# A change to a kernel

A Trainium2 kernel in Tile. Each change is traced through the code before it is run; then its result is given, and at the end why.

## The inputs

From the reference program:

~~~python
D_MODEL = 1024
BATCH = 1
SEQ = 128
DEPTH = 1
DEC_BATCH = 1
DEC_SEQ = 1024
PAST_LEN = 128
GRID_W = 64
MLA_HEADS = 8
Q_LORA = 384
KV_LORA = 256
QK_NOPE = 64
QK_ROPE = 32
V_DIM = 64
QK_SCALE = (QK_NOPE + QK_ROPE) ** -0.5
QBLK = 128
ROPE_BASE = 10000.0
HG_HEADS = 8
HG_DK = 64
HG_DV = 64
CHUNK = 16
D_FF = 2816
EPS = 1e-6
N_MOD = 9
MLA_W = MLA_HEADS * V_DIM
HG_KW = HG_HEADS * HG_DK
HG_W = HG_HEADS * HG_DV
IN_SPLITS = (Q_LORA, KV_LORA, QK_ROPE, HG_KW, HG_KW, HG_KW, HG_W, HG_W, D_MODEL, D_MODEL)
D_IN = Q_LORA + KV_LORA + QK_ROPE + 3 * HG_KW + 2 * HG_W + 2 * D_MODEL
kernel_name = "hybrid_mla_hgrn2_prefix_dit_step"
_drawn_inputs = setup_inputs
def setup_inputs(seed: int = 0) -> dict:
    key = jax.random.key(seed)
    ks = list(jax.random.split(key, 32))
    D = D_MODEL
    def nrm(shape, s=1.0):
        return s * jax.random.normal(ks.pop(), shape, jnp.float32)
    def gain(shape):
        return 1.0 + nrm(shape, 0.1)
    return {
        "x_prompt": nrm((BATCH, SEQ, D)),
        "x_sample": nrm((DEC_BATCH, DEC_SEQ, D)),
        "cache_ckv": nrm((DEC_BATCH, DEPTH, PAST_LEN, KV_LORA)),
        "cache_krope": nrm((DEC_BATCH, DEPTH, PAST_LEN, QK_ROPE)),
        "state_hgrn": nrm((DEC_BATCH, DEPTH, 2, HG_HEADS, HG_DK, HG_DV), 0.5),
        "c": nrm((DEC_BATCH, D)),
        "c_ctx": nrm((D,)),
        "w_ada": nrm((DEPTH, D, N_MOD * D), 0.5 * D ** -0.5),
        "b_ada": nrm((DEPTH, N_MOD * D), 0.01),
        "norm_g": gain((DEPTH, 3, D)),
        "ffn1_w1": nrm((DEPTH, D, D_FF), D ** -0.5),
        "ffn1_w3": nrm((DEPTH, D, D_FF), D ** -0.5),
        "ffn1_w2": nrm((DEPTH, D_FF, D), D_FF ** -0.5),
        "ffn2_w1": nrm((DEPTH, D, D_FF), D ** -0.5),
        "ffn2_w3": nrm((DEPTH, D, D_FF), D ** -0.5),
        "ffn2_w2": nrm((DEPTH, D_FF, D), D_FF ** -0.5),
        "w_in": nrm((DEPTH, D, D_IN), D ** -0.5),
        "q_norm_g": gain((DEPTH, Q_LORA)),
        "w_qb": nrm((DEPTH, Q_LORA, MLA_HEADS * (QK_NOPE + QK_ROPE)), Q_LORA ** -0.5),
        "kv_norm_g": gain((DEPTH, KV_LORA)),
        "w_kvb": nrm((DEPTH, KV_LORA, MLA_HEADS * (QK_NOPE + V_DIM)), KV_LORA ** -0.5),
        "w_up_attn": nrm((DEPTH, MLA_W, D), MLA_W ** -0.5),
        "hg_gamma": nrm((2, DEPTH + 1, HG_KW), 0.5),
        "hg_norm_g": gain((DEPTH, HG_DV)),
        "w_up_rec": nrm((DEPTH, HG_W, D), HG_W ** -0.5),
        "w_out": nrm((DEPTH, D, D), D ** -0.5),
        "final_g": gain((D,)),
    }
def setup_inputs(seed=0):
    import zlib
    import numpy as np
    out = dict(_drawn_inputs(seed))
    spreads = {}
    factors = {'cache_ckv': 8.0,
     'cache_krope': 8.0,
     'state_hgrn': 8.0,
     'b_ada': 2.716,
     'q_norm_g': 8.0,
     'w_qb': 2.747,
     'hg_norm_g': 5.551}
    for name, (base, spread) in spreads.items():
        noise = np.random.default_rng([zlib.crc32(name.encode()), seed]).standard_normal(out[name].shape)
        drawn = base * np.exp(spread * noise) if base else spread * noise
        out[name] = __import__('jax').numpy.asarray(drawn.astype(out[name].dtype))
    for name, factor in factors.items():
        out[name] = (out[name] * factor).astype(out[name].dtype)
    return out
~~~

## The kernel

This version passes the check below. Parts that the changes do not touch are left out, as marked.

~~~python
from contextlib import ExitStack
from functools import partial
from itertools import chain
import concourse.bass as bass
import concourse.tile as tile
from concourse import mybir
from concourse.bass import ts
F32 = mybir.dt.float32
F32R = mybir.dt.float32r
BF16 = mybir.dt.bfloat16
U8 = mybir.dt.uint8
AF = mybir.ActivationFunctionType
ALU = mybir.AluOpType
AX = mybir.AxisListType
PSUM = bass.MemoryType.PSUM
DRAM = bass.MemoryType.DRAM
P = 128
D = 1024
KT = D // P
TL = 1024
TC = 128
T = TL + TC
TW = T + 8
CW = 384
NCH = T // CW
FF = 2816
NF = FF // P
ORDER = (2, 0, 1)
FINAL = (768, 1152), (0, 512), (512, 768)
G = 32
H = 8
# ... lines 32 to 35 left out
QW = T // 4
QUARTERS = [(q * QW, (q + 1) * QW) for q in range(4)]
QS = 3, 0, 1, 2
QORDER = [QUARTERS[q] for q in QS]
PAIRS = (3, 0), (1, 2)
PLAIN = 4, 3
PRODUCTS = (1, 6, 7, 5, 2, 4, 3)
GROUPS = (3, 2), (7, 3), (13, 3)
# ... lines 44 to 47 left out
    lo, hi = span(c)
# ... lines 49 to 72 left out
class Trunk:
    def __init__(self, tc, a, o):
        self.tc, self.nc, self.a, self.o = tc, tc.nc, a, o
    def run(self):
        self.part, self.mode, self.chunks, self.bg = {}, "ffn1", ORDER, iter(())
        nc, tc, a = self.nc, self.tc, self.a
        with ExitStack() as st:
            self.cp = st.enter_context(tc.tile_pool(name="cp", bufs=1))
            self.wp = st.enter_context(tc.tile_pool(name="wp", bufs=1))
            self.tp = st.enter_context(tc.tile_pool(name="tp", bufs=27))
            self.dp = st.enter_context(tc.tile_pool(name="dp", bufs=1, space=DRAM))
            self.consts()
            self.xs = self.dp.tile([KT, P, T], F32, name="xs")
            self.modt = self.cp.tile([P, 9, KT, 2], F32, name="modt")
            self.gs = self.cp.tile([P, 3, KT, 2], F32, name="gs")
            with ExitStack() as s1:
                self.ffn_pools(s1)
                self.start()
                self.ffn_fast(0, 2, 1)
            self.mode = "mix"
            self.mixer()
            with ExitStack() as s1:
                self.mode = "ffn2"
                self.ffn_pools(s1)
# ... lines 97 to 148 stand in the diff
        return self.tp.tile([P, TW], dt, tag="T", name=name)
    def consts(self):
        nc, cp, a = self.nc, self.cp, self.a
        self.cc = cp.tile([P, KT, 2], F32, name="cc")
        nc.sync.dma_start(self.cc, a["cc"])
        self.vec = cp.tile([P, 126], F32, name="vec")
        nc.sync.dma_start(self.vec, a["vecs"])
        self.ident = cp.tile([P, P], F32, name="ident")
        nc.sync.dma_start(self.ident, a["ident"])
        self.ones = cp.tile([P, P], F32, name="ones")
        nc.vector.memset(self.ones, 1.0 / D)
        self.epst = cp.tile([P, 1], F32, name="epst")
        nc.vector.memset(self.epst, EPS)
        self.bada = self.vec[:, 0:72].rearrange("p (m k) -> p m k", m=9)
        self.ng = self.vec[:, 72:96].rearrange("p (m k) -> p m k", m=3)
# ... lines 164 to 183 left out
    def ffn_pools(self, st):
        tc = self.tc
        self.st = "st", 1
        self.nt, self.hfb = (("hf", 3), 3) if self.mode == "ffn1" else (("sl", 4), 3)
        self.fp = st.enter_context(tc.tile_pool(name="fp", bufs=1, reuse_waits="tile"))
        self.pp = st.enter_context(tc.tile_pool(name="pp", bufs=1, space=PSUM, reuse_waits="tile"))
    def hl(self, raw, shape, eng=None, pin=lambda i: i, home=None):
        if home == "half":
            wh, wl = [[self.half(n, F32R)[:, : D // 2] for _ in range(2)] for n in ("wxh", "wxl")]
            for v in range(2):
                src = raw[:, 0, ts(v, D // 2)]
                self.nc.scalar.copy(wh[v], src)
                self.nc.gpsimd.tensor_sub(wl[v], src, wh[v])
            return wh, wl
        if home == "pieces":
            wh, wl = [self.wp.tile(shape, F32R, tag=t, bufs=3, name=t) for t in ("wh", "wl")]
            for v in range(2):
                k = slice(4 * v, 4 * v + 4)
                self.nc.scalar.copy(wh[:, k], raw[:, k])
                self.nc.vector.tensor_sub(wl[:, k], raw[:, k], wh[:, k])
            return wh, wl
        if home == "low":
            wh, wl = [self.wp.tile(shape, F32R, tag=t, bufs=3, name=t) for t in ("wh", "wl")]
            self.nc.scalar.copy(wh, raw)
            n = shape[1] // 2
            for v in range(2):
                k = ts(v, n)
                self.nc.vector.tensor_sub(wl[:, k], raw[:, k], wh[:, k])
            return wh, wl
        if home:
            wh, wl = [home(n)[:, :D].rearrange("p (o d) -> p o d", o=1) for n in ("wxh", "wxl")]
        else:
            wh = self.wp.tile(shape, F32R, tag="wh", bufs=3, name="wh")
            wl = self.wp.tile(shape, F32R, tag="wl", bufs=3, name="wl")
        pin(self.nc.scalar.copy(wh, raw))
        pin((eng or self.nc.gpsimd).tensor_sub(wl, raw, wh))
        return wh, wl
    def load_w(self, src, kt, m, pin=lambda i: i, home=None):
# ... lines 222 to 258 stand in the diff
        acc = small("adac")[:, : 32 * len(ms)].rearrange("p (m h k s) -> p m h k s", m=len(ms), h=2, k=KT)
        junk = small("junk").bitcast(BF16)[:, :HD]
        w2 = w2("wada")
        ws = [w2[:, :HD], w2[:, HD : 2 * HD]]
        units = [(h, i, k) for h in range(2) for i in range(len(ms)) for k in range(KT)]
        def load(n):
            h, i, k = units[n]
            nc.sync.dma_start(ws[n % 2], a["w_aT"][ms[i] - 2, k, :, ts(h, HD)])
        cs = None
        for n, (h, i, k) in enumerate(units):
            if not i and not k:
                cs = [cb() if cb else self.half("cb")[:, :HD] for _ in range(2)]
                row = [self.half("row")[:, :HD] for _ in range(2)] if cb else cs
                for s in range(2):
                    nc.sync.dma_start(row[s], a["cr"][s : s + 1, ts(h, HD)].to_broadcast([P, HD]))
                if not n:
                    load(0)
# ... lines 276 to 287 left out
            if h and k == KT - 1:
                nc.vector.tensor_add(acc[:, i, 0], acc[:, i, 0], acc[:, i, 1])
                b = self.bada[:, ms[i]].unsqueeze(2).to_broadcast([P, KT, 2])
                nc.vector.tensor_tensor(self.modt[:, ms[i]], acc[:, i, 0], b, ALU.add)
                self.ada_end(ms[i])
            yield
    def ada_end(self, m):
        nc = self.nc
        if m in (2, 8):
            nc.vector.tensor_scalar(self.modt[:, m], self.modt[:, m], 0.5, None, ALU.mult)
        if m % 3 == 1:
            nc.vector.scalar_tensor_tensor(
                self.gs[:, m // 3],
                self.modt[:, m],
                1.0,
                self.ng[:, m // 3].unsqueeze(2).to_broadcast([P, KT, 2]),
                ALU.add,
                ALU.mult,
            )
# ... lines 307 to 318 stand in the diff
        nc = self.nc
        n = QW if self.mode == "ffn2" else CW
        if w > n:
            t = self.half("rt")[:, :w]
        else:
            t = self.fp.tile([P, n], F32, tag="hf", bufs=self.hfb, name="rt")[:, :w]
        nc.scalar.activation(r, ps, AF.Ln, bias=self.epst)
        nc.scalar.activation(r, r, AF.Exp, scale=-0.5)
        nc.vector.scalar_tensor_tensor(t, ps, EPS, r, ALU.add, ALU.mult)
        nc.vector.scalar_tensor_tensor(t, t, -0.5, r, ALU.mult, ALU.mult)
        nc.vector.scalar_tensor_tensor(r if out is None else out, t, 1.5, r, ALU.add, ALU.mult)
    def stat(self, c, k):
        nc = self.nc
        lo, hi = span(c)
        cs, n = slice(lo, hi), hi - lo
        sq = self.fp.tile([P, n], F32, tag="hf", bufs=self.hfb, name="sq")
        nc.scalar.activation(sq, self.x[k][:, cs], AF.Square)
        if k == 0:
            self.part[c] = self.bank("up", "acc", n)
            nc.vector.tensor_copy(self.part[c], sq)
        else:
            acc = self.part[c]
            nc.vector.tensor_add(self.rs[:, cs] if k == KT - 1 else acc, acc, sq)
    def norm(self, c, i):
        nc = self.nc
        lo, hi = span(c)
        cs = slice(lo, hi)
        rs = self.rs[:, cs]
        if self.mode != "mix":
            rs = self.bank("ps1", "rsp", hi - lo)
        last = self.mode == "mix"
# ... lines 350 to 355 left out
        for k in range(KT):
            t = self.fp.tile([P, hi - lo], F32, tag=self.nt[0], bufs=self.nt[1], name="xn")
            if last:
                for a, b, s in segs(c):
                    v, th, tl = t[:, a - lo : b - lo], self.xh[k][:, a:b], self.xl[k][:, a:b]
                    g, sh = self.gs[:, i, k, s : s + 1], self.modt[:, 3 * i, k, s : s + 1]
# ... lines 362 to 364 left out
                    nc.vector.scalar_tensor_tensor(tl, v, sh, th, ALU.add, ALU.subtract)
                yield
                continue
            nc.vector.tensor_mul(t, self.x[k][:, cs], rs)
            for a, b, s in segs(c):
                v = t[:, a - lo : b - lo]
                g, sh = self.gs[:, i, k, s : s + 1], self.modt[:, 3 * i, k, s : s + 1]
                nc.scalar.activation(v, v, AF.Identity, scale=g, bias=sh)
            if i == 2:
                q, r, j = self.place(c)
                nc.sync.dma_start(self.hd[r, k % 4][:, 2 * (k // 4) + j], t)
                th, tl = [v[:, k % 4] for v in self.B[q][k // 4]]
            else:
                th, tl = self.xh[k][:, cs], self.xl[k][:, cs]
            nc.scalar.copy(th, t)
            nc.gpsimd.tensor_sub(tl, t, th)
            yield
    def place(self, c):
# ... lines 383 to 404 stand in the diff
        lo, hi = span(c)
        ps = self.pp.tile([P, hi - lo], F32, tag=self.st[0], bufs=self.st[1], name="nps")
        rs = self.rs[:, lo:hi]
        self.nc.tensor.matmul(ps, self.ones, rs, start=True, stop=True)
        self.rstd(rs, ps, hi - lo, out)
    def split(self, q, k, pin):
        nc = self.nc
        for lo, hi, s in segs(QUARTERS[q]):
            g = self.gs[:, 0, k, s : s + 1]
            xv = self.x[k][:, lo:hi]
            hv, lv = [t[:, k % 4, lo - q * QW : hi - q * QW] for t in self.B[q][k // 4]]
            pin(nc.scalar.activation(hv, xv, AF.Identity, scale=g))
            pin(nc.vector.scalar_tensor_tensor(lv, xv, g, hv, ALU.mult, ALU.subtract))
    def mm3(self, ps, terms, start=True, stop=True, pin=lambda i: i):
        nc = self.nc
        n = len(terms)
        for i, (wh, wl, xh, xl) in enumerate(terms):
            pin(nc.tensor.matmul(ps, wh, xh, start=start and i == 0, stop=False))
            pin(nc.tensor.matmul(ps, wh, xl, start=False, stop=False))
            pin(nc.tensor.matmul(ps, wl, xh, start=False, stop=stop and i == n - 1))
    def dense(self, w, c, tag, bufs, m=P):
# ... lines 426 to 431 left out
    def dense_g(self, w, c, tag, bufs, m=P):
        wh, wl = w
        ps = self.pp.tile([m, CW], F32, tag=tag, bufs=bufs, name=tag)
        cs = slice(c * CW, (c + 1) * CW)
# ... lines 436 to 440 left out
    def down(self, ws, hs, gm, c, m, tag="dn", bufs=3):
        nc = self.nc
        lo, hi = span(c)
        cs = slice(lo, hi)
        ps = self.pp.tile([P, hi - lo], F32, tag=tag, bufs=bufs, name=tag)
# ... lines 446 to 455 left out
    def down_group(self, w2, fs, hs, gm, ws=None):
        ws = ws or [self.load_w(w2[f], 1, D) for f in fs]
# ... lines 458 to 463 left out
    def down_last(self, w2, fs, hs, gm, nxt, early={}):
# ... lines 465 to 468 left out
        ws = [early.get(i) or self.load_w(w2[fs[i]], 1, D, home=spare if i == 3 else None) for i in o]
# ... lines 470 to 491 left out
    def down_final(self, ws, hs, gm):
        nc, pin = self.nc, self.tc.keep_in_program_order
        self.lnexp()
        fin = iter(())
        for lo, hi in FINAL:
            n, first, last = hi - lo, (lo, hi) == FINAL[0], (lo, hi) == FINAL[-1]
            steps = (0, 0, 1, 0, 1, 2, 2, 0) if last else (0, 0, 1, 1, 2, 2, 2, 2)
            acc = self.rs[:, lo:hi]
            pend, stat, early = [], None, {}
# ... lines 501 to 503 left out
            if first:
                for m in range(3):
                    early[m] = self.pp.tile([P, n], F32, tag="dn", bufs=3, name="dn")
                    self.mm3(early[m], terms(m)[:3], stop=False, pin=pin)
            for m in range(KT):
# ... lines 509 to 512 left out
                    ps = self.pp.tile([P, n], F32, tag="dn", bufs=3, name="dn")
# ... lines 514 to 517 left out
                for a, b, s in ((lo, min(hi, TL), 0), (max(lo, TL), hi, 1)):
                    if a < b:
                        xv = self.x[m][:, a:b]
                        g = self.modt[:, gm, m, s : s + 1]
                        pin(nc.vector.scalar_tensor_tensor(xv, ps[:, a - lo : b - lo], g, xv, ALU.mult, ALU.add))
                xv = self.x[m][:, lo:hi]
                sq = self.half("sq")[:, :n] if m else acc
                pin(nc.scalar.activation(sq, xv, AF.Square))
                if last and m > 3:
                    pend.append(sq)
                    if m == 4:
                        stat = self.pp.tile([P, n], F32, tag="up", bufs=3, name="nps")
# ... lines 530 to 549 left out
    def final(self, lo, hi, pin, ps=None):
# ... lines 551 to 553 left out
            ps = self.pp.tile([P, n], F32, tag="st", bufs=1, name="nps")
            pin(nc.tensor.matmul(ps, self.ones, r, start=True, stop=True))
        pin(nc.scalar.activation(r, ps, AF.Ln, bias=self.epst))
        pin(nc.scalar.activation(r, r, AF.Exp, scale=-0.5))
# ... lines 558 to 569 left out
        nc, a, cp = self.nc, self.a, self.cp
# ... lines 571 to 582 left out
    def mixer(self):
# ... lines 584 to 590 left out
        with ExitStack() as st:
            self.fp = st.enter_context(tc.tile_pool(name="hp", bufs=1, reuse_waits="tile"))
            self.pp = st.enter_context(tc.tile_pool(name="pp", bufs=1, space=PSUM, reuse_waits="tile"))
            self.st, self.nt, self.hfb = ("sm", 3), ("t", 3), 2
            self.hgrn()
        with ExitStack() as st:
            self.kp = self.fp = st.enter_context(tc.tile_pool(name="kp", bufs=1, reuse_waits="tile"))
            self.pp = st.enter_context(tc.tile_pool(name="pp", bufs=1, space=PSUM, reuse_waits="tile"))
# ... lines 599 to 640 left out
        pt = self.pp.tile([P, CW], F32, tag="sm", bufs=3, name="vt")
# ... lines 642 to 657 left out
        sq = self.tt(F32, "osq")[:, :T]
        nc.scalar.activation(sq, oT[:, :T], AF.Square)
        held, normed = [], []
# ... lines 661 to 687 left out
    def hgrn(self):
        nc, pin = self.nc, self.tc.keep_in_program_order
# ... lines 690 to 693 left out
        A, B = slice(0, 64), slice(64, P)
# ... lines 695 to 726 left out
        for i, _ in enumerate(weave(feed(0))):
# ... lines 728 to 739 left out
        for _ in pre:
# ... lines 741 to 774 left out
        for i, _ in enumerate(work):
# ... lines 776 to 779 left out
        for n, _ in enumerate(self.proj_gate(19, 3, pairs[3])):
# ... lines 781 to 784 left out
        raw = self.wp.tile([P, KT, P], F32, tag="raw", bufs=2, name="raw")
# ... lines 786 to 796 left out
    def tmp(self, n, bufs=1, sh=(P, CW)):
        return self.fp.tile(list(sh), F32, tag=n, bufs=bufs, name=n)
    def scan_pre(self, d, b):
        nc = self.nc
        fs, q, QP, hh = d["f"], d["pair"]["q"], d["QP"], d["h"] % 2
        A, B = slice(0, 64), slice(64, P)
        c0 = b * CW
        X, Y = self.XY
# ... lines 805 to 844 left out
    def scan_lev(self, d, b):
        nc = self.nc
        QP, hh, Gall = d["QP"], d["h"] % 2, d["Gall"]
        A, B = slice(0, 64), slice(64, P)
# ... lines 849 to 875 left out
        for dst, mi, (_, ps) in zip((A1, A2), (0, 1), pair):
# ... lines 877 to 917 left out
        pt = self.pp.tile([P, 3, P], F32, tag="sm", bufs=3, name="kt")
# ... lines 919 to 931 left out
    def scan_out(self, d):
        nc = self.nc
        h, V, QP, Gall, S, dS = d["h"], d["pair"]["V"], d["QP"], d["Gall"], d["S"], d["dS"]
        A, B = slice(0, 64), slice(64, P)
# ... lines 936 to 959 left out
        cs = slice(c * CW, (c + 1) * CW)
        ps = self.pp.tile([P, CW], F32, tag="sm", bufs=3, name="ops")
# ... lines 962 to 964 left out
    def attn(self):
# ... lines 966 to 975 left out
        with tc.tile_pool(name="np", bufs=1, reuse_waits="tile") as self.fp:
# ... lines 977 to 1030 left out
        with tc.tile_pool(name="ap", bufs=1, reuse_waits="tile") as self.fp:
# ... lines 1032 to 1054 left out
        for i, _ in enumerate(weave([v0, q0])):
            if i % 2 == 0:
                next(sums)
        for _, ql in Q:
            nc.gpsimd.memset(ql[96:97, :TL].bitcast(F32), 0.0)
        clear_v(Vs[0])
        for _ in weave([rowmax(0, 0), q1]):
            next(sums, None)
        for _ in sums:
# ... lines 1064 to 1088 left out
        for _ in pre:
# ... lines 1090 to 1094 left out
        ws = [self.load_w(self.a["w_in"][i0 + i], KT, P) for i in range(n)]
        def unit(c):
            tt = self.fp.tile([P, T], F32, tag="nt", bufs=2, name="nt")
            sq = self.fp.tile([P, 2, CW], F32, tag="nsq", bufs=2, name="nsq")
            for i in range(n):
                t = tt[:, ts(i, CW)]
                ps = self.proj(ws[i], c)
                nc.vector.tensor_copy(t, ps)
                nc.scalar.activation(sq[:, min(i, 1)], ps, AF.Square)
                if i:
                    nc.gpsimd.tensor_add(sq[:, 0], sq[:, 0], sq[:, 1])
            yield
            ps = self.pp.tile([P, CW], F32, tag="mx", bufs=2, name="nps")
            nc.tensor.matmul(ps, ones, sq[:, 0], start=True, stop=True)
            r = sq[:, 1]
            self.rstd(r, ps)
            for i in range(n):
                t = tt[:, ts(i, CW)]
                nc.vector.scalar_tensor_tensor(t, t, gain[:, i : i + 1], r, ALU.mult, ALU.mult)
                put(i, c, t)
            yield
        return [unit(c) for c in ORDER]
    def rope_key(self, rope, krs, krf, ktc):
        nc = self.nc
        A, R = slice(0, 64), slice(64, 96)
        w = self.load_w(self.a["w_kr"], KT, 64)
        def unit(c):
            t = self.fp.tile([64, CW], F32, tag="krt", bufs=1, name="krt")
            nc.vector.tensor_copy(t, self.proj(w, c, 64))
            for lo, hi, g in segs(c):
                v = t[:, lo - c * CW : hi - c * CW]
                if g:
                    nc.vector.tensor_copy(krf[R, 1], v[0:32])
                    for i in range(4):
                        nc.vector.tensor_copy(ktc[i][R], v[0:32])
                    continue
                u = self.kp.tile([P, 2, CW], F32, tag="u", bufs=2, name="u")[R, :, : hi - lo]
                nc.vector.tensor_mul(u[:, 0], v[0:32], rope[0:32, lo:hi])
                nc.vector.tensor_mul(u[:, 1], v[32:64], rope[32:64, lo:hi])
                nc.vector.tensor_add(u[:, 0], u[:, 0], u[:, 1])
                nc.scalar.copy(krs[0][R, lo:hi], u[:, 0])
                nc.gpsimd.tensor_sub(krs[1][R, lo:hi], u[:, 0], krs[0][R, lo:hi])
            yield
        return [unit(c) for c in ORDER]
    def rec_half(self):
        nc, (lo, hi) = self.nc, REC
# ... lines 1141 to 1154 left out
        ws = [self.load_up(0)]
# ... lines 1156 to 1193 left out
        raw = self.wp.tile([P, 2, P], F32, tag="raw", bufs=2, name="raw")
# ... lines 1195 to 1199 left out
        raw = self.wp.tile([P, 512], F32, tag="raw", bufs=2, name="rkv").rearrange(kv, v=2, k=2)
        for v, n in enumerate(("w_kn", "w_v")):
            nc.sync.dma_start(raw[:, v], a[n][0])
        t = self.wp.tile([P, 1024], F32R, tag="raw", bufs=2, name="wkv")
        wh, wl = [t[:, ts(i, 512)].rearrange(kv, v=2, k=2) for i in range(2)]
# ... lines 1205 to 1209 left out
        raw, wh, wl = w or self.load_kv(self.a["w_v"][p])
        Vc = self.fp.tile([P, P], F32, tag="vc", bufs=2, name="vc")
        ps = self.pp.tile([P, P], F32, tag=tag[0], bufs=tag[1], name="vps")
# ... lines 1213 to 1230 left out
    def keys(self, p, ck, ckc, KT_, ktc, w=None, tag=("mx", 2)):
        nc = self.nc
        raw, wh, wl = w or self.load_kv(self.a["w_kn"][p])
        A = slice(0, 64)
# ... lines 1235 to 1243 left out
        ps = self.pp.tile([P, P], F32, tag=tag[0], bufs=tag[1], name="kps")
# ... lines 1245 to 1249 left out
    def queries(self, h, qn, rope, q, qcs, tag=("mx", 2)):
        nc = self.nc
        A, R = slice(0, 64), slice(64, 96)
# ... lines 1253 to 1294 left out
        pt = self.pp.tile([1, 512], F32, tag="tr", bufs=1, name="mtr")
# ... lines 1296 to 1299 left out
    def av(self):
# ... lines 1301 to 1304 left out
        wh, wl = v[:, 64 * o : 64 * o + P], v[:, 192 + 64 * o : 192 + 64 * o + P]
        nc.tensor.matmul(po, wh, eh, start=(t == 0), stop=False)
        nc.tensor.matmul(po, wl, eh, start=False, stop=False)
        nc.tensor.matmul(po, wh, el, start=False, stop=(t == 8))
        if t < 8:
            return
        A, B = (slice(0, 64), slice(64, P)) if o == 0 else (slice(64, P), slice(0, 64))
# ... lines 1312 to 1345 left out
        ps = self.pp.tile([P, P], F32, tag="tr", bufs=1, name="sps")
        nc.tensor.matmul(ps, qc, ktc, start=True, stop=True)
        sm = lambda t: self.fp.tile([P, 1], F32, tag=t, bufs=1, name=t)
        nm, sums = sm("nm"), sm("sums")
        Pt = self.fp.tile([P, P], F32, tag="pc", bufs=1, name="pc")
        nc.vector.tensor_reduce(nm, ps, AX.X, ALU.max, negate=True)
        nc.scalar.activation(Pt, ps, AF.Exp, bias=nm, accum_out=sums)
# ... lines 1353 to 1355 left out
        pt = self.pp.tile([P, P], F32, tag="tr", bufs=1, name="ptc")
# ... lines 1357 to 1364 left out
    def half(self, name, dt=F32):
        return self.fp.tile([P, 2 * QW], dt, tag="xp", bufs=6, name=name)
    def wide(self, name, dt=F32):
        return self.fp.tile([P, T], dt, tag="hh", bufs=8, name=name)
    def slim(self, name):
        return self.fp.tile([P, QW], F32, tag="sl", bufs=4, name=name)
    def bank(self, tag, name, n=QW):
        return self.pp.tile([P, n], F32, tag=tag, bufs=3 if tag in ("up", "dn") else 1, name=name)
    def merge(self):
        nc, a = self.nc, self.a
        hl = self.mo
# ... lines 1376 to 1381 left out
        def up(m):
            mh, ml = self.wide("mh", F32R), self.wide("ml", F32R)
            wh, wl = [self.wp.tile([P, KT, P], F32R, tag=t, bufs=3, name=t) for t in ("wh", "wl")]
            raw = self.wp.tile([P, 4, P], F32, tag="raw", bufs=2, name="raw")
# ... lines 1386 to 1403 left out
                    t = self.fp.tile([P, QW], F32, tag="hf", bufs=3, name="mt") if i else ps
# ... lines 1405 to 1412 left out
        for m in range(KT):
            if m % 2 and m < KT - 1 and len(pend) > 1:
                homes = None, partial(self.tt, F32R)
                ws = [self.load_w(wo[f], 1, D, home=home) for (f, _), home in zip(pend, homes)]
            elif m == KT - 1:
                early = {i: self.load_w(wo[pend[i][0]], 1, D, home=homes[i]) for i in range(2)}
# ... lines 1419 to 1426 left out
    def alloc_b(self, l):
        def new(q, n):
            w = QW + (2 if l == 0 and q == QS[0] else 0)
            return self.tt(F32R, n)[:, : 4 * w].rearrange("p (k n) -> p k n", k=4)
        self.B = [[(new(q, "bh"), new(q, "bl")) for _ in range(2)] for q in range(4)]
        self.hd = self.dp.tile([2, 4, P, 4, QW], F32, name=f"hd{l}")
    def whole(self):
        nc = self.nc
        for k in range(KT):
            t = self.wide("hx")
            nc.vector.tensor_mul(t, self.x[k][:, :T], self.rs[:, :T])
            for lo, hi, s in ((0, TL, 0), (TL, T, 1)):
                g, sh = self.gs[:, 0, k, s : s + 1], self.modt[:, 0, k, s : s + 1]
# ... lines 1440 to 1455 left out
    def sums(self):
        nc = self.nc
        self.X = [{}, {}]
        for r, (q0, q1) in enumerate(PAIRS):
            new = lambda n: self.wide(n, F32R) if r else self.tt(F32R, n)
            X = self.X[r]
            for i in (6, 7, 5, 4):
                X[i] = [new("xo")[:, :T].rearrange("p (k n) -> p k n", k=4) for _ in range(2)]
            X[1], X[2], X[3] = self.B[q0][0], self.B[q0][1], self.B[q1][1]
        steps = [(r, k) for r in range(2) for k in range(4)]
        def load(r, k):
            t = [self.half("hb") for _ in range(2)]
            for v in range(2):
                nc.sync.dma_start(t[v], self.hd[r, k][:, 2 * v : 2 * v + 2].rearrange("p a b -> p (a b)"))
            return t
        t = load(*steps[0])
        yield
        for n, (r, k) in enumerate(steps):
            X = self.X[r]
            B = [v[:, j * QW : (j + 1) * QW] for v in t for j in range(2)]
            s = [self.half("hd") for _ in range(2)]
            S = [v[:, j * QW : (j + 1) * QW] for v in s for j in range(2)]
            if n + 1 < len(steps):
                t = load(*steps[n + 1])
            nc.vector.tensor_sub(S[0], B[1], B[0])
            nc.vector.tensor_sub(S[2], B[3], B[1])
            nc.vector.tensor_sub(S[1], B[3], S[0])
            nc.vector.tensor_sub(S[3], B[2], S[1])
            yield
            for v in range(4):
                nc.scalar.copy(X[(5, 6, 7, 4)[v]][0][:, k], S[v])
            yield
            for v in range(4):
                hi, lo = X[(5, 6, 7, 4)[v]]
                nc.vector.tensor_sub(lo[:, k], S[v], hi[:, k])
            yield
    def put(self, dst, src):
        self.nc.sync.dma_start(dst, src)
    def plain_block(self, l, f, ws, after):
        nc = self.nc
        order = [(j, q) for j in range(2) for q in QS]
        if f == 0 and l:
            order = [(j, q) for j in range(2) for q in QS[:3]] + [(j, QS[3]) for j in range(2)]
        s, bias = {}, {}
# ... lines 1500 to 1509 stand in the diff
                    terms = [(wh[:, 4 * h + k], wl[:, 4 * h + k], xh[:, k, :n], xl[:, k, :n]) for k in range(4)]
# ... lines 1511 to 1521 stand in the diff
                    nc.scalar.activation(s[q], ps, AF.Silu)
                else:
                    nc.vector.tensor_mul(s[q], ps[:, :QW], self.rs[:, slice(*QUARTERS[q])])
                    for lo, hi, g in segs(QUARTERS[q]):
                        v = s[q][:, lo - q * QW : hi - q * QW]
                        nc.scalar.activation(v, v, AF.Silu, bias=bias[j][:, g : g + 1])
            else:
                if l:
                    nc.vector.tensor_mul(s[q], ps, s[q])
                else:
                    t = self.fp.tile([P, CW], F32, tag="hf", bufs=self.hfb, name="hf")[:, :QW]
                    nc.vector.tensor_mul(t, ps[:, :QW], self.rs[:, slice(*QUARTERS[q])])
                    for lo, hi, g in segs(QUARTERS[q]):
                        v = slice(lo - q * QW, hi - q * QW)
                        b = bias[j][:, g : g + 1]
                        nc.vector.scalar_tensor_tensor(s[q][:, v], t[:, v], b, s[q][:, v], ALU.add, ALU.mult)
# ... lines 1538 to 1541 left out
    def fast_ops(self, l, fs):
        nc = self.nc
        raws, n = [None, None], 0
        def load(f, i):
            t = raws[i] = self.wp.tile([P, 2, 512], F32, tag="raw", bufs=2, name="raw")
            for v, (j, h) in enumerate((((0, 0), (1, 0)), ((1, 1), (0, 1)))[i]):
                src = self.a["w13"][l, f, j][:, 4 * h : 4 * h + 4].rearrange("p k m -> p (k m)")
                nc.sync.dma_start(t[:, v], src)
# ... lines 1550 to 1566 left out
                t = self.wp.tile([P, 2, 512], F32R, tag=("wh", "wl")[n % 2], bufs=3, name="wo")
# ... lines 1568 to 1574 left out
    def fast_block(self, f, r):
# ... lines 1576 to 1582 left out
        for i in PRODUCTS:
# ... lines 1584 to 1588 left out
            xh, xl = X[i]
            for k in range(4):
                for v, (w, x) in enumerate(((wh, xh), (wh, xl), (wl, xh))):
                    first = home == i and k == 0 and v == 0
                    last = k == 3 and v == 2
# ... lines 1594 to 1626 left out
        u = self.fp.tile([P, CW], F32, tag="hf", bufs=self.hfb, name="hp")[:, :QW]
# ... lines 1628 to 1642 left out
                a, b = [self.fp.tile([P, CW], F32, tag="hf", bufs=self.hfb, name="wq") for _ in range(2)]
# ... lines 1644 to 1660 left out
        units = [(j, n, m) for j, n in enumerate(n for _, n in GROUPS) for m in range(KT // 2)]
# ... lines 1662 to 1664 left out
        def load(u, key):
            if u == len(units):
                return
            g, n, m = units[u]
            j, f = sum(v for _, v in GROUPS[:g]), GROUPS[g][0]
            own = g == len(GROUPS) - 1 and m > 0
            part = lambda t, h: t[:, : h * n * P].rearrange("p (h k d) -> p h k d", h=h, k=n)
            if key in (1, 5, 3):
                if own:
                    return
                t = part(self.fp.tile([P, CW], F32, tag="hf", bufs=self.hfb, name="wq"), 1)[:, 0]
                if key == 1:
                    src = rows_of(f, n, 0, m)
                else:
                    src = self.wsum[j : j + n][:, :, m, {5: 1, 3: 3}[key]].rearrange("k p d -> p k d")
                nc.sync.dma_start(t, src)
                nxt[u, key] = t
            elif key == 6:
                t = part(self.wp.tile([P, 1024], F32, tag="raw", bufs=2, name="raw"), 2)
                for v, kind in enumerate((2, 0)):
                    src = rows_of(f, n, 0, 4 * v + m)
                    if not own:
                        src = self.wsum[j : j + n][:, :, m, kind].rearrange("k p d -> p k d")
                    nc.sync.dma_start(t[:, v], src)
                nxt[u, 6], nxt[u, 7] = t[:, 0], t[:, 1]
            else:
                t = part(self.wide("wr"), 2)
                for v in range(2):
                    nc.sync.dma_start(t[:, v], rows_of(f, n, 1, 4 * v + m))
                nxt[u, 2], nxt[u, 4] = t[:, 0], t[:, 1]
# ... lines 1695 to 1703 left out
                    self.fp.tile([P, CW], F32, tag="hf", bufs=self.hfb, name="ws").rearrange("p (k d) -> p k d", k=n)
# ... lines 1705 to 1731 left out
        def load(u):
            i, k = units[u]
            t = self.half("xr")
            nc.sync.dma_start(t, self.xd[j0 + k][:, SLOTS[i]].rearrange("p r n -> p (r n)"))
            raws.append(t)
# ... lines 1737 to 1749 left out
    def down_sweep(self, g, m, X, ops, made, gm, S, after):
        nc = self.nc
        n = GROUPS[g][1]
        first, last = g == 0, g == len(GROUPS) - 1
        banks = {}
        def add(mi, q, src, new=None):
            for lo, hi, s in segs(QUARTERS[q]):
                xv, v = self.x[mi][:, lo:hi], slice(lo - q * QW, hi - q * QW)
# ... lines 1758 to 1795 left out
    def down_fast(self, w2, X, xg, ops, made, load_x, load_h, split_h, gm, nxt):
        S = [self.tt(F32, "su")[:, :T].rearrange("p (m n) -> p m n", m=4) for _ in range(2)]
        rest = [2, *range(PLAIN[1] + 16, NF)]
        pend, ws = [], []
        self.folds = []
        for g, (f, n) in enumerate(GROUPS):
            new = {} if g else X
            last = g == len(GROUPS) - 1
# ... lines 1804 to 1835 left out
            X = new
# ... lines 1837 to 1846 left out
    def ffn_fast(self, l, gm, nxt):
# ... lines 1848 to 1852 left out
        if l:
            self.xd = self.dp.tile([sum(n for _, n in GROUPS), P, 7, 2, QW], F32, name="xd")
            self.roles = {f + v: (j, v % 2) for j, f in enumerate(range(GROUPS[0][0], PLAIN[1] + 16, 2)) for v in range(2)}
        sums, ops, made = iter(()), iter(()), []
        steps = iter(()) if l else self.whole()
        for f in range(plain):
            ws = self.pre[f] if l == 0 and f < 2 else [self.load_w(self.a["w13"][l, f, j], KT, P) for j in range(2)]
            if f == 2 - l:
                for _ in steps if l == 0 else self.tail:
                    pass
                sums = self.sums()
            if f == plain - 1:
                ops = self.fast_ops(l, range(plain, NF))
            n = 0
            def after():
# ... lines 1868 to 1876 stand in the diff
                n += 1
            self.plain_block(l, f, ws, after)
        for _ in sums:
            pass
        made = [w for w in made if w]
        self.B = None
        pend, ws, raws = [], [], []
        ada = self.ada_sum((8,) if l else (2, 3, 4, 5), None, partial(self.tt, F32), self.slim)
        tile = partial(self.tt, F32) if l == 0 else self.wide
        split = partial(self.wide, dt=F32R) if l == 0 else partial(self.tt, F32R)
        spare = partial(self.tt, F32R) if l == 0 else partial(self.wide, dt=F32R)
        def load_x(k):
            t = self.tt(F32, f"x{k}")
            nc.sync.dma_start(t[:, :T], self.xs[k] if l else self.a["xT"][k])
# ... lines 1891 to 1900 left out
        def split_h(f, raw):
            new = partial(self.tt, F32R) if f in (16, 17) and not l else split
            hh, hl = new(name="hh")[:, :T], new(name="hl")[:, :T]
# ... lines 1904 to 1914 left out
        sums = self.pair_weights(w2) if l else iter(())
# ... lines 1916 to 1979 left out
def layout(inp):
    import numpy as np
    f = lambda n: np.asarray(inp[n])
    tiles = lambda w: np.ascontiguousarray(
        w.reshape(w.shape[0] // P, P, -1, P).transpose(2, 1, 0, 3)
    )
    cols = lambda v: v.reshape(-1, P).T
    a = {}
    a["xT"] = np.concatenate([f("x_sample")[0].T, f("x_prompt")[0].T], 1).reshape(KT, P, T)
    a["cc"] = np.stack([cols(f("c")[0]), cols(f("c_ctx"))], 2)
    gam = f("hg_gamma").reshape(2, 2, H, 64)
    a["vecs"] = np.concatenate(
        [
            cols(f("b_ada")[0]),
            cols(f("norm_g")[0].reshape(-1)),
            cols(f("final_g")),
            cols(f("q_norm_g")[0]),
            cols(f("kv_norm_g")[0]),
            np.concatenate([f("hg_norm_g")[0]] * 2)[:, None],
            gam[:, 0].transpose(0, 2, 1).reshape(P, H),
            gam[:, 1].transpose(0, 2, 1).reshape(P, H),
# ... lines 2001 to 2007 stand in the diff
        [np.stack([tiles(f(f"ffn{l}_w1")[0]), tiles(f(f"ffn{l}_w3")[0])], 1) for l in (1, 2)]
    )
    a["w2"] = np.stack([f(f"ffn{l}_w2")[0].reshape(NF, P, 1, D) for l in (1, 2)])
    wi = f("w_in")[0]
    o = np.cumsum([0, 384, 256, 32, 512, 512, 512, 512, 512, 1024, 1024])
    qc, kvc, kr, hq, hff, hfb, hi, hgt, ga, gr = [wi[:, o[i] : o[i + 1]] for i in range(10)]
    sl = lambda w, i, n: w[:, i * n : (i + 1) * n]
    ws = []
    for p in range(4):
        for h in (2 * p, 2 * p + 1):
            ws += [sl(hff, h, 64), sl(hfb, h, 64)]
# ... lines 2019 to 2022 left out
    a["w_kr"] = np.concatenate([kr, kr[:, swap]], 1).reshape(KT, P, 64).transpose(1, 0, 2)
    wq = f("w_qb")[0].reshape(384, H, 96)
# ... lines 2025 to 2088 left out
~~~

## The check

Each version is built for the chip and then run in the instruction-level simulator with its race detector on. The run must end, and the outputs must be finite and agree with the reference within bounds. A version can fail by a data race, a semaphore race, a deadlock, NaN or inf, wrong values, a read of memory that it has not written, or a refusal by the build. The simulator fills memory that was never written with NaN and refuses most reads of bytes that still belong to an earlier tile. Tile gives a tile its slot at its first write; tiles of one tag take their slots in the order in which the code first writes them, while other ready work may be reordered; a deadlock over slots is found when the kernel is built.

## Change 1, to the kernel above

~~~diff
--- before.py
+++ after.py
@@ -97,52 +97,116 @@
                 self.merge()
                 self.ffn_fast(1, 8, 3)
     def start(self):
-        nc, a, pp = self.nc, self.a, self.pp
-        self.sc = self.fp.tile([P, KT, 32], F32, name="sc")
-        nc.vector.memset(self.sc, 0.0)
-        nc.scalar.activation(self.sc[:, :, 0:2], self.cc, AF.Silu)
+        nc, a, pp, fp = self.nc, self.a, self.pp, self.fp
         pin = self.tc.keep_in_program_order
-        wada = lambda k: self.wide("wada")
-        raw = [self.wide("raw0")[:, :D].rearrange("p (k m) -> p k m", k=KT) for _ in range(2)]
+        sc = fp.tile([P, KT, 32], F32, name="sc")
+        nc.vector.memset(sc, 0.0)
+        nc.scalar.activation(sc[:, :, 0:2], self.cc, AF.Silu)
+        sel = fp.tile([P, 2, 2], F32, name="sel")
+        iv = self.ident.rearrange("p (v h r) -> p v h r", v=2, h=2)
+        nc.vector.tensor_add(sel, iv[:, :, 0, 0:2], iv[:, :, 1, 0:2])
+        b1 = fp.tile([P, KT], F32, name="b1")
+        nc.vector.tensor_scalar(b1, self.bada[:, 1], 1.0, None, ALU.add)
+        raw = [self.wp.tile([P, KT, P], F32, tag="raw", bufs=2, name="raw") for _ in range(2)]
         self.x = [self.tt(F32, f"x{k}") for k in range(KT)]
         self.new_rs()
+        self.alloc_b(0)
+        wa = {}
+        def load(what):
+            for c in what:
+                if c in "ab":
+                    j = "ab".index(c)
+                    pin(nc.sync.dma_start(raw[j], a["w13"][0, 0, j]))
+                elif c == "w":
+                    k = len(wa)
+                    wa[k] = [self.wide("wada")[:, :D].rearrange("p (k n) -> p k n", k=KT) for _ in range(2)]
+                    for v in range(2):
+                        pin(nc.sync.dma_start(wa[k][v], a["w_a01"][k, v]))
+                else:
+                    k = int(c)
+                    pin(nc.sync.dma_start(self.x[k][:, :T], a["xT"][k]))
+        def sums(k):
+            ps = pp.tile([P, P], F32, tag="ps1", bufs=1, name="adap")
+            for i in range(4):
+                for g in range(4):
+                    n = 4 * (g % 2) + i
+                    pin(
+                        nc.tensor.matmul(
+                            ps[32 * g : 32 * g + 32, :],
+                            sc[:, n, :],
+                            wa[k][g // 2][:, n, :],
+                            start=(i == 0),
+                            stop=(i == 3),
+                            tile_position=(0, 32 * g),
+                            skip_group_check=True,
+                        )
+                    )
+            row = fp.tile([P, P], F32, tag="hf", bufs=self.hfb, name="adar")
+            pin(nc.scalar.copy(row, ps))
+            return row
+        def vectors(k, row):
+            ps = pp.tile([P, 2, 2], F32, tag="ps1", bufs=1, name="adat")
+            pin(nc.tensor.matmul(ps, row, sel, start=True, stop=True))
+            ng = self.ng[:, 0, k : k + 1].to_broadcast([P, 2])
+            pin(nc.vector.scalar_tensor_tensor(self.gs[:, 0, k], ps[:, 1], b1[:, k : k + 1], ng, ALU.add, ALU.mult))
+            sh = self.modt[:, 0, k]
+            pin(nc.vector.tensor_scalar(sh, ps[:, 0], self.bada[:, 0, k : k + 1], None, ALU.add))
+            hi, lo = [t[:, k % 4, QW : QW + 2] for t in self.B[QS[0]][k // 4]]
+            pin(nc.vector.tensor_copy(hi, sh))
+            pin(nc.vector.tensor_sub(lo, sh, hi))
+        def square(k):
+            for v in range(2):
+                c = ts(v, 2 * QW)
+                sq = self.rs[:, c] if k == 0 else self.half("sq")
+                pin(nc.scalar.activation(sq, self.x[k][:, c], AF.Square))
+                if k:
+                    pin((nc.vector if k == KT - 1 else nc.gpsimd).tensor_add(self.rs[:, c], self.rs[:, c], sq))
+        load("a0wb1w")
+        ws = [self.hl(raw[j], [P, KT, P], nc.vector, pin) for j in range(2)]
+        square(0)
+        vectors(0, sums(0))
+        rest = iter(("2w", "3w", "4w", "5w", "6w", "7w", "", ""))
+        homes = {(0, 3): "up", (1, 3): "dn", (0, 0): "up", (1, 0): "dn", (0, 1): "up", (1, 1): "dn", (0, 2): "st"}
+        cols = {q: QW + 2 * (q == QS[0]) for q in QS}
+        ps = {u: self.bank(t, "ps", cols[u[1]]) for u, t in homes.items()}
+        def unit(j, q, k):
+            (wh, wl), (xh, xl), n = ws[j], self.B[q][k // 4], cols[q]
+            term = wh[:, k], wl[:, k], xh[:, k % 4, :n], xl[:, k % 4, :n]
+            self.mm3(ps[j, q], [term], start=k == 0, stop=k == KT - 1, pin=pin)
+        var = []
+        def stat(c):
+            p = pp.tile([P, CW], F32, tag="ps1", bufs=1, name="nps")
+            cs = slice(c * CW, (c + 1) * CW)
+            pin(nc.tensor.matmul(p, self.ones, self.rs[:, cs], start=True, stop=True))
+            v = self.half("var")[:, :CW]
+            pin(nc.scalar.copy(v, p))
+            var.append((self.rs[:, cs], v))
         for k in range(KT):
-            nc.sync.dma_start(self.x[k][:, :T], a["xT"][k])
-            if k in (2, 4):
-                nc.sync.dma_start(raw[k // 2 - 1], a["w13"][0, 0, k // 2 - 1])
+            load(next(rest))
+            last = k == KT - 1
+            for i, q in enumerate(QS):
+                self.split(q, k, pin)
+                unit(0, q, k)
+                if q != QS[-1]:
+                    unit(1, q, k)
+                if last:
+                    if i < 3:
+                        stat(ORDER[i])
+                elif i == 0:
+                    row = sums(k + 1)
+                elif i == 1:
+                    vectors(k + 1, row)
+            if not last:
+                square(k + 1)
+        w1 = self.load_w(a["w13"][0, 1, 0], KT, P, pin)
+        ps[1, QS[-1]] = self.bank("ps1", "ps")
         for k in range(KT):
-            for c in ORDER:
-                self.stat_first(c, k, pin)
-        self.stat_three(pin)
-        ws = [self.hl(raw[j], [P, KT, P], nc.vector, pin) for j in range(2)]
-        for _ in self.ada_pe(1, wada, pin):
-            pass
-        self.alloc_b(0)
-        units = [(0, q) for q in QS] + [(1, q) for q in QS[:2]]
-        ps = {u: self.bank(("up", "dn")[i // 3], "ps") for i, u in enumerate(units)}
-        m0 = self.ada_pe(0, wada, pin)
-        for k in range(KT):
-            for q in QS:
-                self.split(q, k, pin)
-            if k == KT - 1:
-                w1 = self.load_w(a["w13"][0, 1, 0], KT, P, pin)
-            for j, q in units:
-                (wh, wl), (xh, xl) = ws[j], self.B[q][k // 4]
-                term = wh[:, k], wl[:, k], xh[:, k % 4, :QW], xl[:, k % 4, :QW]
-                self.mm3(ps[j, q], [term], start=k == 0, stop=k == KT - 1)
-            for _ in range((0, 0, 0, 1, 2, 2, 2, 1)[k]):
-                next(m0)
-        next(m0, None)
+            unit(1, QS[-1], k)
+        self.lnexp()
+        for r, v in var:
+            self.rstd(r, v)
         self.pre = ws, (w1, self.load_w(a["w13"][0, 1, 1], KT, P, pin))
-        self.shift()
-        self.early, self.bias = ps, []
-        for j in range(2):
-            pb = pp.tile([P, 2], F32, tag="ps1", bufs=1, name="pb")
-            for k in range(KT):
-                nc.tensor.matmul(pb, raw[j][:, k], self.modt[:, 0, k], start=k == 0, stop=k == KT - 1)
-            bias = self.cp.tile([P, 2], F32, tag="bias", bufs=6, name="bias")
-            nc.vector.tensor_copy(bias, pb)
-            self.bias.append(bias)
+        self.early = ps
     def new_rs(self):
         self.rs = self.tt(F32, "rs")
     def tt(self, dt, name):
@@ -222,37 +286,6 @@
         raw = self.wp.tile([P, kt, m], F32, tag="raw", bufs=2, name="raw")
         pin(self.nc.sync.dma_start(raw, src))
         return self.hl(raw, [P, kt, m], None, pin, home)
-    def ada_pe(self, m, buf, pin=lambda i: i):
-        nc, a = self.nc, self.a
-        ps = self.pp.tile([P, 256], F32, tag="ps1", bufs=1, name="adap")
-        for k in range(KT):
-            w = buf(k)[:, :D]
-            pin(nc.sync.dma_start(w, a["w_ada"][k * P : (k + 1) * P, m * D : (m + 1) * D]))
-            for g in range(4):
-                pin(
-                    nc.tensor.matmul(
-                        ps[32 * g : 32 * g + 32, :],
-                        self.sc[:, k, :],
-                        w[:, 256 * g : 256 * g + 256],
-                        start=(k == 0),
-                        stop=(k == KT - 1),
-                        tile_position=(0, 32 * g),
-                        skip_group_check=True,
-                    )
-                )
-            yield
-        row = self.fp.tile([P, 256], F32, tag="hf", bufs=self.hfb, name="adar")
-        nc.scalar.copy(row, ps)
-        pt = self.pp.tile([P, 2, P], F32, tag="ps1", bufs=1, name="adat")
-        for q in range(2):
-            nc.tensor.transpose(pt[:, q, :], row[:, q * P : (q + 1) * P], self.ident)
-        nc.vector.tensor_tensor(
-            self.modt[:, m].rearrange("p (g q) j -> p q g j", q=2),
-            pt.rearrange("p q (g r) -> p q g r", r=32)[:, :, :, 0:2],
-            self.bada[:, m].rearrange("p (g q) -> p q g", q=2).unsqueeze(3).to_broadcast([P, 2, 4, 2]),
-            ALU.add,
-        )
-        self.ada_end(m)
     def ada_sum(self, ms, cb, w2, small):
         nc, a = self.nc, self.a
         HD = D // 2
@@ -307,12 +340,6 @@
     def alloc_h(self):
         hl = [(self.tt(F32R, f"xh{k}"), self.tt(F32R, f"xl{k}")) for k in range(KT)]
         self.xh, self.xl = zip(*hl)
-    def shift(self):
-        for k in range(KT):
-            sh = self.modt[:, 0, k, :]
-            hi, lo = [t[:, k % 4, QW : QW + 2] for t in self.B[QS[0]][k // 4]]
-            self.nc.vector.tensor_copy(hi, sh)
-            self.nc.vector.tensor_sub(lo, sh, hi)
     def lnexp(self):
         self.tc.keep_in_program_order(self.nc.scalar.preload_act_table_set("natural_log_exp_and_others"))
     def rstd(self, r, ps, w=CW, out=None):
@@ -383,22 +410,6 @@
         q = c[0] // QW
         r = int(q in PAIRS[1])
         return q, r, PAIRS[r].index(q)
-    def stat_first(self, c, k, pin):
-        nc = self.nc
-        cs = slice(c * CW, (c + 1) * CW)
-        xv, acc = self.x[k][:, cs], self.rs[:, cs]
-        sq = acc if k == 0 else self.fp.tile([P, CW], F32, tag="hf", bufs=self.hfb, name="sq")
-        pin(nc.scalar.activation(sq, xv, AF.Square))
-        if k:
-            pin(nc.vector.tensor_add(acc, acc, sq))
-    def stat_three(self, pin):
-        nc = self.nc
-        ps = [self.bank(t, "nps", CW) for t in ("st", "up", "dn")]
-        for c, p in zip(ORDER, ps):
-            pin(nc.tensor.matmul(p, self.ones, self.rs[:, c * CW : (c + 1) * CW], start=True, stop=True))
-        self.lnexp()
-        for c, p in zip(ORDER, ps):
-            self.rstd(self.rs[:, c * CW : (c + 1) * CW], p)
     def stat_end(self, c, out=None):
         if c == self.chunks[0]:
             self.lnexp()
@@ -1500,10 +1511,10 @@
         early = not l and not f
         for j, q in order:
             wh, wl = ws[j]
-            if early and (j, q) in self.early:
+            n = QW + (2 if not l and q == QS[0] else 0)
+            if early:
                 ps = self.early[j, q]
             else:
-                n = QW + (2 if not l and f and q == QS[0] else 0)
                 ps = self.bank("up", "ps", n)
                 for h in range(2):
                     xh, xl = self.B[q][h]
@@ -1511,11 +1522,9 @@
                     self.mm3(ps, terms, start=h == 0, stop=h == 1)
                     if h == 0:
                         after()
-                if n > QW:
-                    bias[j] = self.cp.tile([P, 2], F32, tag="bias", bufs=6, name="bias")
-                    nc.vector.tensor_copy(bias[j], ps[:, QW:n])
-            if early:
-                bias[j] = self.bias[j]
+            if n > QW:
+                bias[j] = self.cp.tile([P, 2], F32, tag="bias", bufs=6, name="bias")
+                nc.vector.tensor_copy(bias[j], ps[:, QW:n])
             if j == 0:
                 s[q] = self.slim("sl")
                 if l:
@@ -1868,9 +1877,9 @@
                 nonlocal n
                 if l and f == 0:
                     next(self.tail, None)
-                elif f < 2 - l:
+                elif f == 1 - l:
                     next(steps, None)
-                else:
+                elif f:
                     next(sums, None)
                 if f == plain - 1 and n > 7 and n % 2:
                     made.append(next(ops))
@@ -2001,7 +2010,7 @@
         ],
         1,
     )
-    a["w_ada"] = f("w_ada")[0]
+    a["w_a01"] = f("w_ada")[0][:, : 2 * D].reshape(KT, P, 2, KT, P).transpose(3, 2, 1, 0, 4)
     a["w_aT"] = f("w_ada")[0][:, 2 * D :].T.reshape(7, KT, P, D)
     a["cr"] = np.concatenate([f("c"), f("c_ctx")[None]])
     a["w13"] = np.stack(
~~~

### Trace

1. Hunks in order.
 - `start`: local `sc`, `sel`, `b1` in `fp`. `raw` moves from tag `hh` to `wp` tag `raw`. Pinned `load`, `sums`, `vectors`, `square`, `unit`, `stat` use `ps1`, `hf`, `xp`, `hh`, `rs`, `gs[:,0]`, `modt[:,0]` and `B`. The early banks go from six to eight, and `self.bias` goes.
 - `ada_pe`, `shift`, `stat_first` and `stat_three` are removed.
 - `plain_block`: every f=0 unit of l=0 is early, and the bias comes from columns QW:n.
 - `after`: `steps` advances only at f=1 for l=0.
 - `layout`: `w_a01` replaces `w_ada`.

2. Does `w_a01` have the right axes? `reshape(KT, P, 2, KT, P)` gives (k_in, p, v, k_out, col), and `transpose(3, 2, 1, 0, 4)` gives (k_out, v, p, k_in, col). `a["w_a01"][k, v]` is therefore [128, 8, 128], equal to the `wa[k][v]` view of `[:, :D]`. Column block v of width D is m=0 (shift) or m=1 (scale), and `sc[:, n, s]` holds silu(c) at n*128+p. Input and weight indices agree.

3. Do `sums` and `vectors` cover all of K? For g=0 and 1, v=0 and n = 0..3 and 4..7. For g=2 and 3, v=1 with the same split. Four passes per quadrant give eight K-tiles per vector. `start=(i == 0)` is per quadrant: the Trainium skill's PSUM page says a first matmul clears bits only in its bank × the quadrants it writes, so quadrant g+1 does not erase g. Column tiles at 32g match the output partitions, and the full K makes one row tile.
`sel` = ident(v, h=0, r=0..1) + ident(v, h=1, r=0..1), so sel[p,v,s] is 1 at p=64v+s and p=64v+32+s. `row.T @ sel` gives [dim, v, s], the sum of groups 2v and 2v+1. Rows 32g+2 to 32g+31 of `row` are zero, because `nc.vector.memset(sc, 0.0)` leaves zeros there. All 128 × 128 of `ps` is written before `scalar.copy(row, ps)`, so no NaN enters.

4. Are `gs` and `modt` what the old path made? `(ps[:, 1] + b1) * ng` with b1 = bada[:,1]+1 is (1+scale)*norm_g. `modt[:,0,k]` is shift plus bada. The shapes are [P,2], with one PSUM tensor input each. `modt[:, 1]` is now never written. The printed readers take `modt[:, 3 * i]`, `modt[:, 0]`, `modt[:, gm]` with gm 2 or 8 in the FFNs and, in `ada_end`, `modt[:, m]` for the `ms` of `ada_sum`, which start at 2 (`ms[i] - 2`); row 1 is read by none of them. Closed for the printed lines.

5. Load order by hand. `load("a0wb1w")` issues raw0, x0, wa0, raw1, x1, wa1. Trip k=0 loads x2 and wa2, then calls `sums(1)` and `vectors(1)`, then `square(1)`: all present. Trip k=3 loads x5 and wa5, uses wa4 (loaded in trip 2) and squares x4. Trip 5 loads x7 and wa7; trip 6 uses wa7 and squares x7; trip 7 loads nothing and calls `stat`. `rest` has eight entries for eight `next` calls.
Slots of `hh`: four wada tiles before the loop, six after trip 0, eight after trip 1. Trip 2 needs the ninth and tenth, which are wa0's slots, last read by `sums(0)` issued before the loop. The pinned DMA can proceed.

6. PSUM banks. `homes` takes up×3, dn×3 and st×1, and `ps1` is the eighth. First writes at k=0 run (0,3),(1,3),(0,0),(1,0),(0,1),(1,1),(0,2), the dictionary's order. Can `ps1` with one slot block? adap(k+1) is drained by `scalar.copy(row, ps)` before adat(k+1), which is drained by `gs` and `sh` on VectorE before the next adap. In trip 7 three `stat` tiles each drain through `copy(v, p)`. Then `ps[1, QS[-1]]`, that is (1,2), takes `ps1` and runs k=0..7 in its own loop. Each producer and drain precedes the next first write in program order, so pinning closes no cycle. Width is at most 290 fp32, or 384 for `stat`, below 512.

7. Shift columns. `cols[3]`=290 and `alloc_b` gives q=3 w=290; 4*290=1160=TW. `unit(j, 3, k)` reads columns 288:290 of `k % 4`. The writer is `vectors(k)`: before the loop for k=0, in trip k-1 otherwise. `split` writes 0:288, always ahead of the unit. Summed over k, columns 288:290 hold W^T shift, three-term like the f=1 path. In `plain_block` q=3 is first of both j groups, so `bias[j]` exists before q=0 needs it; n=290 only there. For l=1, n=288 and no bias is copied, while its branch is `Silu(ps)`.

8. Statistics. `square(0)` writes rs over 0:576 and 576:1152; k=1..6 add on GpSimd (SBUF only), k=7 on VectorE. `stat` then multiplies by ones=1/D. Could rs be overwritten by `rstd` before a `stat` matmul reads it? `rstd` comes after all three matmuls in code, each on its own 384-column slice, and Tile orders that write after the read. `rstd(r, v)` takes SBUF `v`; both SBUF inputs start at partition 0. w=384 is not above CW=384, so `t` is an `hf` tile.
Slots of `xp`: two `sq` per trip, released by their adds. Three `var` tiles stay live until `rstd`: 3 ≤ 6, and no `half` tile comes between.

9. Slots elsewhere. Tag T: x 8, rs 1, B 16 = 25 of 27. `wh`/`wl`: ws[0], ws[1], w1 fill three. The fourth, `load_w(a["w13"][0, 1, 1])`, waits for ws[0], last read by `unit(0, 2, 7)`, which stands before it and does not need it. `raw`: the third tile waits for `hl(raw[0])`, finished before the loop. `hf`: eight rows, then three `t`, never more than three needed together. SBUF growth is `sel` (16 bytes) and `b1` (32 bytes), before padding.

10. The ACT table: could an unpinned Ln run ahead of `lnexp()`? The Trainium skill's ScalarE page says the back end places a load before each activation that needs one, so an early Ln would cost a switch, not a wrong set.

11. `after` and `steps`. At l=0, f=0 nothing is advanced; f=1 advances `whole`; at f=2 `for _ in steps if l == 0` drains it before `self.sums()` loads `self.hd`. For f=2, 3 `elif f:` gives `sums` as before, and `n` counts at f=3 are unchanged. For l=1, f=0 takes the tail and f≥1 takes `sums`, as before. The tail of `plain_block` and part of `whole` are left out; the printed order of `whole` before `sums` holds regardless.

12. Removed names: `self.sc`, `self.bias`, `ada_pe`, `shift`, `stat_first` and `stat_three` have no printed user left. A user in left-out lines cannot be excluded.

13. Weighing: no fault follows from the printed lines. The riskiest access is the f=0 read of shift columns 288:290 inside the early matmuls, closed by `vectors(k + 1, row)` in trip k ahead of trip k+1. Next is the single `ps1` slot, closed by the drain before each reuse. The forecast is a pass.

Verdict before the run: it passes the check (chance of passing: 86 in 100).

### Result

The version passed the check.

## Why change 1 passed

A near version deadlocked:

~~~text
DeadlockException: Deadlock detected!
Tile rt_728 (needed by I-731, InstTensorScalarPtr from kernel.py::354) is waiting for a slot of tag 'hf' of pool 'fp' (bufs=3); all of that tag's slots are held by var_665, var_677, var_689.
Tile ps_787 (needed by I-788, InstMatmult from kernel.py::433) is waiting for a slot of tag 'up' of pool 'pp' (bufs=3); all of that tag's slots are held by ps_182, ps_184, ps_186.
Tile wh_1093 (needed by I-1095, InstTensorCopy from kernel.py::282) is waiting for a slot of tag 'wh' (without tag= or offset=, a tile's tag is its name) of pool 'wp' (bufs=3); all of that tag's slots are held by wh_1087, wh_698, wh_748.
[cut]
~~~

From that version to this one:

~~~diff
--- before.py
+++ after.py
@@ -179,5 +179,5 @@
             cs = slice(c * CW, (c + 1) * CW)
             pin(nc.tensor.matmul(p, self.ones, self.rs[:, cs], start=True, stop=True))
-            v = fp.tile([P, CW], F32, tag="hf", bufs=self.hfb, name="var")
+            v = self.half("var")[:, :CW]
             pin(nc.scalar.copy(v, p))
             var.append((self.rs[:, cs], v))
~~~

`stat` makes three `var` tiles, and all stay live until the `rstd(r, v)` calls after the loop. `rstd` itself needs a tile: w is 384, n is `CW` = 384, so `w > n` fails and `t` takes tag `hf`, bufs 3. Its first write is `scalar_tensor_tensor(t, ps, EPS, r, ...)`, where `ps` is `v`. That instruction both needs the new slot and is a reader that `v` must wait for.

With `v` on `hf`, the three `var` tiles hold every slot and `t` can never start. The message shows this: `rt_728` waits while `var_665, var_677, var_689` hold all of `hf`. The other waits are likely downstream: `ps_787` waits for `up` banks that hold early products, which `plain_block` can read out only with `self.rs` from `rstd`; `wh_1093` follows.

`v = self.half("var")[:, :CW]` moves them to `xp`, bufs 6. Earlier `sq` tiles there end with their adds, so three fit, and `hf` serves `t`, whose last reader is the end of the same `rstd`.

The deciding rule comes from the code's buffer counts and the message: a tile needs a free slot at its first write, and an input read by that write is not yet free.

On a chip. No chip run of this version is shown, and a pass in the simulator leaves that open.

The trace in hindsight. The forecast was right. Step 8 decided it: "Three `var` tiles stay live until `rstd`: 3 ≤ 6", with `t` "an `hf` tile". Step 9 completed it by counting `hf` as eight rows and then three `t`. Step 13 named the shift columns and the `ps1` slot as riskiest and did not rank the slots used by `rstd`, where the near version broke. Step 12 left open a user of a removed name in unprinted lines, and step 4 limited its claim on `modt[:, 1]` to printed lines; the pass settles both for the simulated run.

To carry over. When several tiles are kept live for a later helper call, add the scratch tile that the helper takes inside to the count for their tag, above all where the helper's first write to it reads one of the kept tiles.
